# A change to a kernel

A Trainium2 kernel in raw Bass. Each change is traced through the code before it is run; then its result is given, and at the end why.

## The inputs

From the reference program:

~~~python
D_MODEL = 1024
BATCH = 1
SEQ = 256
DEPTH = 1
EPS = 1e-6
POOL_WINDOWS = (2, 4, 8, 16)
N_POOL_GROUPS = len(POOL_WINDOWS)
POOL_WIDTH = D_MODEL // 2
POOL_GC = POOL_WIDTH // N_POOL_GROUPS
HEAD_DIM = 64
N_Q_HEADS = (D_MODEL // 2) // HEAD_DIM
N_KV_HEADS = 2
GROUP = N_Q_HEADS // N_KV_HEADS
ATTN_WIDTH = N_Q_HEADS * HEAD_DIM
KV_WIDTH = N_KV_HEADS * HEAD_DIM
WINDOW = 128
BLOCK = 128
NEG_INF = -1e30
ROPE_THETA = 500000.0
ROT_DIM = HEAD_DIM // 4
N_BRANCHES = 2
GATE_WIDTH = N_BRANCHES * D_MODEL
IN_SPLITS = (POOL_WIDTH, POOL_WIDTH + ATTN_WIDTH, POOL_WIDTH + ATTN_WIDTH + KV_WIDTH,
             POOL_WIDTH + ATTN_WIDTH + 2 * KV_WIDTH)
IN_WIDTH = POOL_WIDTH + ATTN_WIDTH + 2 * KV_WIDTH + GATE_WIDTH
D_FF = 4 * D_MODEL
DEPTH_2 = 2
GRID_W = 64
CTX_LEN = 256
N_MIXERS = 3
FFN_HIDDEN = -(-8 * D_MODEL // (3 * 256)) * 256
CONV_WIDTH = 3
MLA_HEADS = D_MODEL // 64
MLA_Q_LORA = 3 * D_MODEL // 4
MLA_KV_LORA = D_MODEL // 4
MLA_NOPE = 64
MLA_ROPE = 32
def setup_inputs(seed=0):
    out = dict(first_inputs(seed))
    for name, value in second_inputs(seed + 1).items():
        if name != "x":
            out[name + "_2"] = value
    return out
def setup_inputs(seed=0):
    import zlib
    import numpy as np
    out = dict(_drawn_inputs(seed))
    spreads = {}
    factors = {'b_in': 3.151,
     'attn_sinks': 4.764,
     'ctx_2': 24.871,
     'norm_mix_g_2': 6.808,
     'norm_ffn_g_2': 64.0,
     'conv_b_2': 64.0,
     'mla_q_norm_g_2': 64.0,
     'mla_w_q_up_2': 10.459,
     'mla_kv_norm_g_2': 64.0,
     'mla_qn_nope_g_2': 64.0,
     'mla_qn_rope_g_2': 64.0,
     'mla_kn_nope_g_2': 64.0,
     'mla_kn_rope_g_2': 64.0,
     'c_ctx_2': 3.572,
     'mla_w_in_2': 2.849,
     'mla_w_kv_up_2': 2.822,
     'mla_w_out_2': 2.831}
    for name, (base, spread) in spreads.items():
        noise = np.random.default_rng([zlib.crc32(name.encode()), seed]).standard_normal(out[name].shape)
        drawn = base * np.exp(spread * noise) if base else spread * noise
        out[name] = jnp.asarray(drawn.astype(out[name].dtype))
    for name, factor in factors.items():
        out[name] = (out[name] * factor).astype(out[name].dtype)
    return out
~~~

## The kernel

This version passes the check below. Parts that the changes do not touch are left out, as marked.

~~~python
import contextlib
from collections import Counter
import concourse.bass as bass
import numpy as np
from concourse import mybir
P = 128
D = 1024
KT = D // P
SEQ = 256
NT = SEQ // P
CHUNK = 4096
COLS = 512
EPS = 1e-6
ALIGN = 512
POOL_WINDOWS = (2, 4, 8, 16)
POOL = 512
HEADS = 8
HD = 64
KVH = 2
IN_W = 3328
Q0, K0, V0, G0 = POOL, POOL + HEADS * HD, POOL + HEADS * HD + KVH * HD, POOL + HEADS * HD + 2 * KVH * HD
# ... lines 22 to 24 left out
GH = 4
NOPE, ROPE, VD = 64, 32, 64
QK = NOPE + ROPE
# ... lines 28 to 31 left out
SECTIONS = (
    ("w_in", 2, 4096), ("w_kv", 1, 2048), ("w_gates", 4, 4096), ("w_branch", 4, 4096), ("w_out", 2, 4096), ("mod_scale", 2, 4096),
    ("mlp", 24, 4096), ("mod_gate0", 2, 4096), ("conv_in", 8, 3072), ("conv_out", 2, 4096),
# ... lines 35 to 37 left out
    ("ffn1", 16, 4096), ("ffn1_half", 1, 2048),
)
def _stream():
    def weight(section, i, width=CHUNK):
        return (section, i, width, False)
# ... lines 43 to 51 stand in the diff
        out += [weight("conv_in", f, 3072)] + first[f:f + 1]
    out += [weight("conv_out", 0), weight("conv_out", 1)]
    out += [weight("ffn0_first", 0), mod("mod_gate1", 0), weight("ffn0_half", 0, 2048), mod("mod_gate1", 1)]
    second = [mod("mlp", 13), mod("mlp", 15), mod("mlp", 19), mod("mlp", 21)] + [mod("ffn0", 4 * i + 1) for i in range(4)]
    second += [mod("mod_gate2", 0), mod("mod_gate2", 1), mod("mod_gate3", 0), mod("mod_gate3_half", 0)]
    for i in range(4):
        for j, at in enumerate((0, 2, 3)):
            out += [weight("ffn0", 4 * i + at), second[3 * i + j]]
    out += [weight("ffn0", i) for i in (16, 17, 18)] + [weight("mla_in", i, KT * MLA_W) for i in (2, 0, 1)]
    out += [weight("mla_kv", 0, KVT * COLS), weight("mla_q", 0, QKT * GH * QK)]
    for g in range(1, MH // GH):
        out += [weight("mla_q", g, QKT * GH * QK), weight("mla_kv", g, KVT * COLS)]
    out += [weight("mla_out", 0), weight("mla_out", 1)] + [weight("ffn1", i) for i in range(16)] + [weight("ffn1_half", 0, 2048)]
    return out
STREAM = _stream()
WEIGHT_AT = [i for i, c in enumerate(STREAM) if not c[3]]
MOD_AT = [i for i, c in enumerate(STREAM) if c[3]]
WEIGHTS = len(WEIGHT_AT)
X_UPDATES = 16
FIRST_QUARTERS = [(j * CHUNK // 4, (j + 1) * CHUNK // 4) for j in range(4)]
UNITS_BEFORE_CONV = 2 * 3 + 2 + 2 * 4 + 8 + 2 + 8 + 4 + 4 * 12
UNITS_BEFORE_MLA = 218
COL_NAMES = (("g_mix", KT), ("g_mlp", KT), ("pool_scale", 4), ("norm_mix", 2 * KT), ("norm_ffn", 2 * KT),
             ("q_norm", QKT), ("kv_norm", KVT), ("conv_k0", KT), ("conv_k1", KT), ("conv_k2", KT), ("conv_b", KT),
             ("cond", 2 * KT), ("mod_b", 64))
COL, _at = {}, 0
# ... lines 78 to 95 left out
        self.n, self.turn, self.per = Counter(), None, {}
    def at(self, name, back=0):
        value = self.n[name] - back
        assert value >= 0, name
        if self.turn is not None and self.per.get(name):
            assert value > 0, name
            return self.turn * self.per[name] + value
        return value
    def step(self, name, k=1):
        self.n[name] += k
        return self.at(name)
# ... lines 107 to 115 left out
        self.turn, self.per = None, {}
def build(nc, a, out):
# ... lines 118 to 120 left out
    def at(name, shape, offset, dtype=f32):
        return nc.alloc_sbuf_tensor_at(name, shape, dtype, offset=base + offset)
    K = 1024
    raw = at("raw", [P, 2, CHUNK], 0)
    w_hi = at("w_hi", [P, 2, CHUNK], 32 * K, f32r)
    w_lo = at("w_lo", [P, 2, CHUNK], 64 * K, f32r)
    x = at("x", [P, NT, D], 96 * K)
    ACT0 = 104 * K
    act_parts = at("act_parts", [P, 2, 2, KT, SEQ], ACT0, f32r)
    act_hi, act_lo = act_parts[:, 0, :, :, :], act_parts[:, 1, :, :, :]
    XN0 = 136 * K
    xn = at("xn", [P, 2, D], XN0)
# ... lines 133 to 147 left out
    stat = at("stat", [P, 160], M1 + 6 * K + 64 + 512)
    coef = at("coef", [P, 4, KT, 2], M1 + 6 * K + 64 + 512 + 640)
    PH = -(-(M1 + 6 * K + 64 + 512 + 640 + 256) // ALIGN) * ALIGN
    END = nc.sbuf_usable_end - base
    assert PH + 48 * K <= END, (PH, END)
    proj = at("proj", [P, NT, IN_W], PH)
    w_pool = at("w_pool", [P, 4, P], PH + 26 * K)
    diff = at("diff", [P, 4, SEQ], PH + 28 * K)
    qT = at("qT", [HD, HEADS, SEQ], PH + 32 * K)
    g_post1 = at("g_post1", [P, D], PH + 32 * K)
# ... lines 158 to 160 left out
    ypool_hi = at("ypool_hi", [P, 4, SEQ], ACT0 + 8 * K, f32r)
    ypool_lo = at("ypool_lo", [P, 4, SEQ], ACT0 + 12 * K, f32r)
    yattn_hi = at("yattn_hi", [P, 4, SEQ], ACT0 + 24 * K, f32r)
    yattn_lo = at("yattn_lo", [P, 4, SEQ], ACT0 + 28 * K, f32r)
# ... lines 165 to 171 left out
    mlp = at("mlp", [P, NT, D], PH + 24 * K)
    h1 = at("h1", [P, 2, NT, COLS], PH + 32 * K)
# ... lines 174 to 219 left out
    def row(name, n):
        return rows[:, ROW[name]:ROW[name] + n]
    def table(name, n, parts=P, j=0):
        return tab[0:parts, TAB[name] + j:TAB[name] + j + n]
    ident = table("ident", P)
# ... lines 225 to 230 stand in the diff
    mod_ps = nc.alloc_psum_tensor("mod_ps", [P, COLS], f32)
    small = nc.alloc_psum_tensor("small", [P, COLS], f32)
    S = nc.alloc_semaphore
    loaded = [S("loaded0"), S("loaded1")]
    first_quarter_loaded = [S("first_quarter_loaded0"), S("first_quarter_loaded1"), S("first_quarter_loaded2")]
# ... lines 236 to 242 left out
    hi_ready = S("hi_ready")
    lo_ready = S("lo_ready")
# ... lines 245 to 248 left out
    post1_loaded = S("post1_loaded")
# ... lines 250 to 252 left out
    gemm_done = S("gemm_done")
    gemm_read = S("gemm_read")
    tr_done = S("tr_done")
    tr_read = S("tr_read")
# ... lines 257 to 264 left out
    ss_done = S("ss_done")
    root_ready = S("root_ready")
    rstd_ready = S("rstd_ready")
    xn_ready = S("xn_ready")
    norm_hi = S("norm_hi")
    norm_ready = S("norm_ready")
    x_ready = S("x_ready")
    dve_chain = S("dve_chain")
    gates_ready = S("gates_ready")
# ... lines 274 to 276 left out
    scores_done = S("scores_done")
    pv_done = S("pv_done")
    sink_in = S("sink_in")
    sink_exp = S("sink_exp")
# ... lines 281 to 286 stand in the diff
    h_hi = S("h_hi")
    h_lo = S("h_lo")
    pe_root = S("pe_root")
    pe_sum = S("pe_sum")
# ... lines 291 to 310 left out
        half = width // 2
        return [(h * half, (h + 1) * half) for h in range(2)]
    with nc.Block() as block:
        @block.sync
        def _(sp):
            def slot_free(at):
# ... lines 317 to 320 left out
                else:
                    sp.wait_ge(lo_ready, 2 * (WEIGHT_AT.index(at - 2) + 1))
            def load_mla_in(i, slot):
                first, second = (a["mla_in"][c].rearrange("p (k n) -> p k n", k=KT) for c in range(2))
# ... lines 325 to 327 left out
                elif i == 1:
                    cut = COLS - MLA_W
                    sp.dma_start(dst[:, :, 0:cut], first[:, :, MLA_W:COLS]).then_inc(loaded[slot], 16)
                    sp.dma_start(dst[:, :, cut:MLA_W], second[:, :, 0:MLA_W - cut]).then_inc(rest_loaded[0], 16)
                else:
                    cut = MLA_W - ROPE
                    sp.dma_start(dst[:, :, 0:cut], second[:, :, COLS - cut:COLS]).then_inc(loaded[slot], 16)
# ... lines 335 to 339 left out
            for i, (section, k, width, _) in enumerate(STREAM):
# ... lines 341 to 343 left out
                elif i == 0:
# ... lines 345 to 347 left out
                    sp.dma_start(proj[:, 1, 0:G0], spread_bias(0, G0)).then_inc(bias_loaded, 16)
# ... lines 349 to 351 left out
                if i == 1:
                    sp.dma_start(proj[:, 1, G0:IN_W], spread_bias(G0, IN_W)).then_inc(bias_rest_loaded, 16)
                    sp.dma_start(mask[:, :], a["mask"]).then_inc(bias_rest_loaded, 16)
                    sp.dma_start(w_pool[:, :, :], a["w_pool"].rearrange("g c d -> c g d")).then_inc(bias_rest_loaded, 16)
            for t in range(NT):
                sp.wait_ge(x_ready, X_UPDATES - NT + 1 + t)
# ... lines 358 to 360 left out
        def _(pool):
            def gate_bias(g, slots):
                src = a["mod_gate_b"][2 * g:2 * g + 2, :].rearrange("(o a) n -> o (a n)", o=1).to_broadcast([P, D])
                for k in slots:
                    pool.dma_start(gate[:, k, :], src).then_inc(gate_bias_loaded, 16)
            pool.wait_ge(gemm_done, UNITS_BEFORE_CONV)
            gate_bias(0, (0, 1))
            pool.wait_ge(x_ready, 8)
            gate_bias(1, (0, 1))
            pool.wait_ge(x_ready, 12)
            gate_bias(2, (0,))
            gate_bias(3, (1,))
            n = Count()
            def chained(ins):
                ins.then_inc(pe_chain, 1)
                pool.wait_ge(pe_chain, n.step("chain"))
            every = [P, 2 * NT, ROPE]
            pool.wait_ge(pe_rstd, 1)
            chained(pool.tensor_tensor(pe[:, :, :], pe[:, :, :],
                                       stat[:, RS + 8:RS + 12].rearrange("p (t o) -> p t o", o=1).to_broadcast(every), ALU.mult))
            chained(pool.tensor_tensor(pe[:, :, :], pe[:, :, :],
# ... lines 382 to 392 left out
            pool.wait_ge(gemm_done, UNITS_BEFORE_MLA)
            for tt in range(2 * NT):
                last = pool.tensor_copy(kg[:, tt, :, NOPE:QK], pe[:, tt:tt + 1, :].to_broadcast([P, GH, ROPE]))
            last.then_inc(pe_in_keys, 1)
            def turned_queries(g, t):
                def halves(ap, k):
# ... lines 399 to 401 left out
                src, tmp = qg[:, t, :, NOPE:QK], qr_t[:, t, :, :]
# ... lines 403 to 406 left out
                pool.tensor_tensor(src, src, tmp, ALU.add).then_inc(q_rotated, 1)
            def late_keys(g):
                pool.wait_ge(keys_recip, g + 1)
                for tt in range(NT, 2 * NT):
                    k = kg[:, tt, :, 0:NOPE]
                    rstd = stat[:, GQ + NT * GH + GH * tt:GQ + NT * GH + GH * tt + GH].rearrange("p (a o) -> p a o", o=1)
                    pool.tensor_tensor(k, k, rstd.to_broadcast([P, GH, NOPE]), ALU.mult).then_inc(late_keys_ready, 1)
# ... lines 414 to 421 left out
        def _(te):
            n = Count()
            def chunk():
                n.step("chunk")
                split_half(1)
                return (n.n["chunk"] - 1) % 2
            def split_half(back):
                te.wait_ge(lo_ready, 2 * n.at("chunk") - back)
            def weights(s, j0, j1):
                return w_hi[:, s, j0:j1], w_lo[:, s, j0:j1]
# ... lines 432 to 436 left out
            def unit():
                n.step("unit")
                if n.n["unit"] > rot["banks"]:
                    te.wait_ge(gemm_read, n.at("unit", rot["banks"]))
                return bank[(n.n["unit"] - 1 - rot["first"]) % rot["banks"]]
            def product(dst, terms, second=None, also=None, before_last=None, pauses=None):
                for j, ((sh, sl), (mh, ml)) in enumerate(terms):
                    for signal, value in (pauses or {}).get(j, ()):
                        te.wait_ge(signal, value)
                    if before_last and j == len(terms) - 1:
                        before_last()
                    if j == second:
                        split_half(0)
                        if also:
                            also()
                    te.matmul(dst, sh, mh, start=(j == 0), stop=False)
                    te.matmul(dst, sh, ml, start=False, stop=False)
                    last = te.matmul(dst, sl, mh, start=False, stop=(j == len(terms) - 1))
                return last
# ... lines 456 to 463 left out
            def act_rows(tt, k):
                t = slice((tt % NT) * P, (tt % NT + 1) * P)
                return act_hi[:, tt // NT, k, t], act_lo[:, tt // NT, k, t]
            def turn(pieces):
                n.step("tr")
                if n.n["tr"] > 2:
                    te.wait_ge(tr_read, n.at("tr", 2))
                dst = turned[(n.n["tr"] - 1) % 2]
                for j, src in enumerate(pieces):
                    m = src.shape[-1]
                    last = te.transpose(dst[0:m, j * P:(j + 1) * P], src, ident)
                last.then_inc(tr_done, 1)
            def turn_rows(buf):
                te.wait_ge(xn_ready, n.step("xn"))
                for half in range(2):
                    turn([xn[:, buf, (4 * half + j) * P:(4 * half + j + 1) * P] for j in range(4)])
            def mod_product(j, of):
                m = n.step("mod")
                at, slot = MOD_AT[m - 1] // 2, MOD_AT[m - 1] % 2
                te.wait_ge(loaded[slot], 16 * (at + 1))
                if m == 1:
                    te.wait_ge(cond_ready, 1)
                if j == 0 and n.n["batch"]:
                    te.wait_ge(mod_row_ready, n.at("batch"))
                if j == of - 1:
                    n.step("batch")
                for k in range(KT):
                    q = 32 * (k % 4)
                    last = te.matmul(mod_ps[q:q + 32, :], cond[:, k, 6 - 2 * j:38 - 2 * j], raw[:, slot, k * COLS:(k + 1) * COLS],
                                     start=(j == 0 and k < 4), stop=(j == of - 1 and k >= 4))
                last.then_inc(mod_done, 1)
# ... lines 495 to 535 left out
            def rows_chunk():
                s = chunk()
                for t in range(NT):
                    b = unit()
                    product(b[:, :], [(act_rows(t, k), weights(s, k * COLS, (k + 1) * COLS)) for k in range(KT)],
                            second=4 if t == 0 else None).then_inc(gemm_done, 1)
# ... lines 542 to 548 left out
            def scores(u):
# ... lines 550 to 552 left out
                for e in range(2):
                    last = te.matmul(b[:, e * nk:(e + 1) * nk], qT[:, 2 * p + e, t * P:(t + 1) * P], kT[:, p // 2, 0:nk],
                                     start=True, stop=True)
                last.then_inc(gemm_done, 1)
# ... lines 557 to 559 left out
            def values(u, tr):
# ... lines 561 to 563 left out
                te.wait_ge(tr_read, tr)
                for e in range(2):
                    for j in range(t + 1):
                        last = te.matmul(small[:, (2 * p + e) * HD:(2 * p + e + 1) * HD], pT[:, u % 2, e * (t + 1) + j, :],
                                         proj[:, j, V0 + (p // 2) * HD:V0 + (p // 2 + 1) * HD], start=(j == 0), stop=(j == t))
                last.then_inc(pv_done, 1)
# ... lines 570 to 577 left out
            te.wait_ge(tr_read, n.at("tr"))
# ... lines 579 to 581 left out
            for pair in range(2):
                b = unit()
                for g in (2 * pair, 2 * pair + 1):
                    last = te.matmul(b[:, (g % 2) * SEQ:(g % 2 + 1) * SEQ], w_pool[:, g, :], diff[:, g, :], start=True, stop=True)
                last.then_inc(gemm_done, 1)
            for u in range(2, 4):
                scores(u)
            rows_chunk()
            attend(0)
            for u in range(4, 8):
# ... lines 592 to 629 stand in the diff
            def down():
                s = chunk()
                for t in range(NT):
                    b = unit()
                    product(b[:, :], [((h1_hi[:, j, t * P:(t + 1) * P], h1_lo[:, j, t * P:(t + 1) * P]),
                                       weights(s, j * COLS, (j + 1) * COLS)) for j in range(8)],
                            second=4 if t == 0 else None, also=hidden_split).then_inc(gemm_done, 1)
# ... lines 637 to 644 stand in the diff
                    turn_rows(0)
                down()
                if i == 1:
                    mod_turn()
                if i == 2:
                    turn_rows(1)
# ... lines 651 to 657 left out
            def conv_in():
                s = chunk()
                for part in (1, 2, 0):
                    b = unit()
                    product(b[:, :].rearrange("p (s t) -> p s t", s=2), [(w, moving(k)) for k, w in enumerate(conv_weights(s, part))],
                            second=5 if part == 1 else None).then_inc(gemm_done, 1)
            rotation(3)
            mod_product(0, 2)
            te.wait_ge(norm_ready, n.step("norm", 4))
            s = chunk()
            for j, part in enumerate((1, 2, 0)):
                b = unit()
                product(b[:, SEQ:2 * SEQ], [(w, (act_hi[:, 1, k, :], act_lo[:, 1, k, :])) for k, w in enumerate(conv_weights(s, part))],
                        second=5 if part == 1 else None)
                if j < 2:
                    turn_rows(j)
            te.wait_ge(norm_ready, n.step("norm", 4))
            for j, part in enumerate((1, 2, 0)):
                product(bank[j][:, 0:SEQ], [(w, (act_hi[:, 0, k, :], act_lo[:, 0, k, :])) for k, w in enumerate(conv_weights(s, part))]
                        ).then_inc(gemm_done, 1)
# ... lines 678 to 893 left out
            def o_rows(first=False):
                s = chunk()
                for t in range(NT):
# ... lines 897 to 899 left out
                    product(b[:, :], [((o_hi[:, k, q], o_lo[:, (k + 2) % KT, q]), weights(s, k * COLS, (k + 1) * COLS)) for k in range(KT)],
                            second=4 if t == 0 else None).then_inc(gemm_done, 1)
# ... lines 902 to 905 left out
            te.wait_ge(norm_ready, n.step("norm", 4))
# ... lines 907 to 913 left out
            def down1(p, kts, since):
                te.wait_ge(hidden_ready, n.at("hidden", since))
                s = chunk()
                for t in range(NT):
                    for cb in range(2):
                        b = unit()
                        product(b[:, :], [((h3_hi[:, p, k, t * P:(t + 1) * P], h3_lo[:, p, k, t * P:(t + 1) * P]),
                                           weights(s, (kts * cb + k) * COLS, (kts * cb + k + 1) * COLS)) for k in range(kts)],
                                second=0 if cb == 1 and t == 0 else None).then_inc(gemm_done, 1)
# ... lines 923 to 936 left out
        def _(act):
            n = Count()
            def split(width=CHUNK, rest=None, halves=(0, 1)):
                if 0 in halves:
                    n.step("split")
                c = n.n["split"]
                if c > WEIGHTS:
                    return
                assert STREAM[WEIGHT_AT[c - 1]][2] == width, (c, width)
                s, at = (c - 1) % 2, WEIGHT_AT[c - 1]
                turns = 16 * (at // 2 + 1)
                if n.turn is not None:
                    turns = n.turn * (8 * n.per["split"]) + turns
                act.wait_ge(loaded[at % 2], turns)
                if rest is not None:
                    act.wait_ge(rest_loaded[rest], 16)
                if n.n["unit"]:
                    act.wait_ge(gemm_done, n.at("unit"))
                for first, end in [halves_of(width)[k] for k in halves]:
                    part = slice(first, end)
# ... lines 957 to 963 stand in the diff
                    act.activation(junk, src, ACT.Square, accum_out=stat[:, SS + k:SS + k + 1]).then_inc(ss_done, 1)
                    n.step("ss")
# ... lines 966 to 972 stand in the diff
                n.step("xn")
            def scaled_hi(dsts):
                for dst in dsts:
                    n.step("tr")
                    n.step("scaled")
                    act.wait_ge(tr_read, n.at("tr"))
# ... lines 979 to 981 left out
            def plain_hi(dst):
                n.step("tr")
                act.wait_ge(tr_done, n.at("tr"))
                k = (n.n["tr"] - 1) % 2
                width = int(np.prod(dst.shape[1:]))
                act.activation(dst, turned[k][:, 0:width].rearrange("p (a b) -> p a b", a=dst.shape[1]), ACT.Copy).then_inc(tr_hi, 1)
            def act_dst(hi, q, half, t):
                return hi[:, q, 4 * half:4 * half + 4, t * P:(t + 1) * P]
            def mod_copy(mods):
# ... lines 991 to 995 left out
                act.wait_ge(mod_done, n.step("mod", mods))
# ... lines 997 to 1004 left out
            def first_quarter(j):
                act.wait_ge(first_quarter_loaded[j] if j < 3 else loaded[0], 16)
                first, end = FIRST_QUARTERS[j]
                act.activation(w_hi[:, 0, first:end], raw[:, 0, first:end], ACT.Copy).then_inc(hi_ready if j % 2 else first_hi, 1)
# ... lines 1009 to 1024 left out
            def gates_sigmoid(k):
                split()
                for t in range(NT):
                    act.wait_ge(gemm_read, n.step("unit"))
                    g = proj[:, t, G0 + k * COLS:G0 + (k + 1) * COLS]
                    act.activation(g, g, ACT.Sigmoid).then_inc(gates_ready, 1)
            def exps(u):
# ... lines 1032 to 1036 left out
                for e in range(2):
                    last = act.activation(prob[:, u % 4, e, 0:nk], score[:, u % 2, e, 0:nk], ACT.Exp,
                                          bias=stat[:, NM + 2 * u + e:NM + 2 * u + e + 1],
                                          accum_out=stat[:, LS + 2 * u + e:LS + 2 * u + e + 1])
                last.then_inc(probs_ready, 1)
# ... lines 1042 to 1053 left out
            for pair in range(2):
                act.wait_ge(gemm_read, n.step("unit"))
                act.activation(ypool_hi[:, 2 * pair:2 * pair + 2, :], diff[:, 2 * pair:2 * pair + 2, :], ACT.Copy).then_inc(pool_hi, 1)
# ... lines 1057 to 1065 left out
            act.wait_ge(gemm_done, n.at("unit"))
            act.dma_start(g_post1[:, :], a["g_mix_post"].rearrange("(o n) -> o n", o=1).to_broadcast([P, D])).then_inc(post1_loaded, 16)
            split()
            n.step("unit", 4)
            for t in range(NT):
                plain_hi(yattn_hi[:, 0:4, t * P:(t + 1) * P])
# ... lines 1072 to 1105 stand in the diff
            rot = {"first": 0}
            def square_hidden(k):
                split()
                for pair in range(2):
                    if n.n["square"] >= 4:
                        act.wait_ge(hidden_ready, n.at("square", 3))
                    for e in range(2):
                        first_part(h1[:, k, pair, e * SEQ:(e + 1) * SEQ])
# ... lines 1114 to 1116 left out
            def mlp_turn(i):
# ... lines 1118 to 1123 left out
                if i == 2:
                    act.wait_ge(ctx_loaded, 16)
                    roots([(ctx[:, t, :], xn[:, t, :], t) for t in range(NT)], D)
                    for t in range(NT):
                        rows_out(xn[:, t, :], ctx[:, t, :], t)
                    high(1, 0)
                split(CHUNK if i < 3 else 3072)
                n.step("unit", 2)
                if i == 1:
                    mod_turned()
                if i == 2:
# ... lines 1135 to 1145 stand in the diff
            rows_out(xn[:, 1, :], x[:, 1, :], 1)
            high(0, 0)
            high(0, 1)
            split(3072)
            act.wait_ge(tr_done, n.at("tr"))
# ... lines 1151 to 1165 left out
            def norm_both(ahead):
                def root(tt):
                    act.wait_ge(x_ready, n.step("x"))
                    roots([(res(tt), junk[:, :], tt)], D)
                def high(t):
                    scaled_hi([act_dst(act_hi, 0, half, t) for half in range(2)])
# ... lines 1172 to 1371 left out
        def _(ve):
            n = Count()
            def chained(ins):
                ins.then_inc(dve_chain, 1)
                ve.wait_ge(dve_chain, n.step("chain"))
            def split(width=CHUNK, halves=(0, 1)):
                if 0 in halves:
                    n.step("split")
                if n.n["split"] > WEIGHTS:
                    return
                s, at = (n.n["split"] - 1) % 2, WEIGHT_AT[n.n["split"] - 1]
                for half in halves:
                    first, end = halves_of(width)[half]
                    part = slice(first, end)
                    ve.wait_ge(hi_ready, 2 * n.at("split") - 1 + half)
                    ve.tensor_tensor(w_lo[:, s, part], raw[:, at % 2, part], w_hi[:, s, part].bitcast(f32),
                                     ALU.subtract).then_inc(lo_ready, 1)
# ... lines 1389 to 1391 left out
            def unit():
                ve.wait_ge(gemm_done, n.step("unit"))
                return bank[(n.n["unit"] - 1 - rot["first"]) % rot["banks"]]
            def recips(ks):
                for k in ks:
                    ve.wait_ge(root_ready, n.step("root"))
                    ve.reciprocal(stat[:, RS + k:RS + k + 1], stat[:, RT + k:RT + k + 1]).then_inc(rstd_ready, 1)
                    n.step("rstd")
# ... lines 1400 to 1429 left out
            def plain_rows(hi, lo):
                n.step("tr")
                ve.wait_ge(tr_hi, n.step("tr_hi"))
                b = (n.n["tr"] - 1) % 2
                m, w = lo.shape[1], lo.shape[2]
                ve.tensor_tensor(lo, turned[b][:, 0:m * w].rearrange("p (a b) -> p a b", a=m), hi.bitcast(f32),
                                 ALU.subtract).then_inc(tr_read, 1)
            def act_dst(buf, q, half, t):
                return buf[:, q, 4 * half:4 * half + 4, t * P:(t + 1) * P]
            def gain_cols(name, j, m):
                return col(name, j, m).rearrange("p (a o) -> p a o", o=1)
            def gained(name, t):
                return [(gain_cols(name, 4 * half, 4), None, act_dst(act_hi, 0, half, t), act_dst(act_lo, 0, half, t)) for half in range(2)]
# ... lines 1443 to 1463 left out
            def post_norm(src, g, t):
                recips([t])
                ve.wait_ge(rstd_ready, n.at("rstd"))
                chained(ve.scalar_tensor_tensor(src, src, stat[:, RS + t:RS + t + 1], g[:, :], ALU.mult, ALU.mult))
                ve.tensor_tensor(x[:, t, :], x[:, t, :], src, ALU.add).then_inc(x_ready, 1)
                n.step("x")
# ... lines 1470 to 1527 left out
            ve.tensor_copy(kT[:, :, :], turned[(n.n["tr"] - 1) % 2][0:HD, :].rearrange("p (j t) -> p j t", j=KVH)).then_inc(tr_read, 1)
            gates_bias(1)
            def maxima(u):
# ... lines 1531 to 1537 left out
                ve.scalar_tensor_tensor(sc, b[:, 0:2 * nk].rearrange("p (e k) -> p e k", e=2), HD ** -0.5, seen,
                                        ALU.mult, ALU.add).then_inc(gemm_read, 1)
# ... lines 1540 to 1543 left out
            def probs_out(first):
                t = first // 4
                ve.wait_ge(negmax_ready, first + 4)
                ve.tensor_tensor(stat[:, ES + 8 * t:ES + 8 * t + 8], row("sinks", HEADS), stat[:, NM + 8 * t:NM + 8 * t + 8],
                                 ALU.add).then_inc(sink_in, 1)
                for u in range(first, first + 4):
# ... lines 1550 to 1553 left out
                    ve.tensor_copy(pT[:, u % 2, 0:m, :], turned[(n.n["tr"] - 1) % 2][:, 0:m * P].rearrange("p (a b) -> p a b", a=m)
                                   ).then_inc(tr_read, 1)
# ... lines 1556 to 1573 left out
            for pair in range(2):
                g = slice(2 * pair, 2 * pair + 2)
                ve.wait_ge(pool_hi, pair + 1)
                ve.tensor_tensor(ypool_lo[:, g, :], diff[:, g, :], ypool_hi[:, g, :].bitcast(f32), ALU.subtract).then_inc(pool_lo, 1)
            gates_bias(2)
            probs_out(0)
            for u in range(4, 8):
# ... lines 1581 to 1622 stand in the diff
                b = unit()
                ve.wait_ge(part_copied, n.step("part"))
                ve.tensor_tensor(dst, dst, b[:, SEQ:2 * SEQ], ALU.add).then_inc(gemm_read, 1)
            def rectify(i, k):
# ... lines 1627 to 1640 left out
            def down_rows(cb, width=CHUNK):
                split(width)
                for t in range(NT):
                    b = unit()
                    dst = mlp[:, t, cb * COLS:(cb + 1) * COLS]
                    ve.tensor_tensor(dst, b[:, :], dst, ALU.add).then_inc(gemm_read, 1)
# ... lines 1647 to 1702 left out
            def add_gated(tt, cb, g, last):
# ... lines 1704 to 1708 left out
                ins = ve.tensor_tensor(r, r, gated[:, k, :], ALU.add)
# ... lines 1710 to 1901 left out
                    ve.tensor_copy(prT[:, u % 4, :, :], turned[(n.n["tr"] - 1) % 2][:, :].rearrange("p (a b) -> p a b", a=4)).then_inc(tr_read, 1)
# ... lines 1903 to 2036 left out
    mlp = []
    up, down = _blocks(v["w_up"][0]), v["w_down"][0]
# ... lines 2039 to 2068 left out
    for name, n, width in SECTIONS:
# ... lines 2070 to 2098 left out
~~~

## The check

Each version is built for the chip and then run in the instruction-level simulator with its race detector on. The run must end, and the outputs must be finite and agree with the reference within bounds. A version can fail by a data race, a semaphore race, a deadlock, NaN or inf, wrong values, a read of memory that it has not written, or a refusal by the build. The simulator fills memory that was never written with NaN and refuses most reads of bytes that still belong to an earlier tile. The race detector takes semaphore waits and drains, with what follows from them, as order. Queue order serves between TensorE's matmuls and transposes, except in the row-tile case below; on another engine it does not order a compute instruction's write after an earlier compute instruction's read, whatever the distance. It also counts as data races, when nothing orders them, two engines on one PSUM bank and 32-partition quadrant, reads included; two matmuls from different row tiles of one tiling mode into one bank and quadrant; and two Pool instructions in which different Q7 cores both read or both write the same 16 partitions, the cores being counted from each operand's start partition. A wait on an engine's compute instruction covers its earlier compute instructions. Most reads of SBUF or PSUM bytes last written under another tensor's name are refused, padding included.

## Change 1, to the kernel above

~~~diff
--- before.py
+++ after.py
@@ -43,9 +43,10 @@
     def mod(section, i):
         return (section, i, CHUNK, True)
     out = [weight("w_in", 0), weight("w_in", 1), weight("w_kv", 0, 2048)] + [weight("w_gates", i) for i in range(4)]
-    out += [weight("w_branch", 0), mod("w_branch", 1), weight("w_branch", 2), mod("w_branch", 3), weight("w_out", 0), weight("w_out", 1)]
-    out += [mod("mod_scale", 0), weight("mlp", 0), mod("mod_scale", 1)] + [weight("mlp", j) for j in (2, 4, 5)]
-    for i in range(1, 4):
+    out += [weight("w_branch", 0), weight("w_branch", 2), weight("w_out", 0), weight("w_out", 1)]
+    out += [weight("mlp", 0), mod("w_branch", 1), weight("mlp", 2), weight("mlp", 4), mod("w_branch", 3), weight("mlp", 5)]
+    out += [weight("mlp", 6), mod("mod_scale", 0), weight("mlp", 8), weight("mlp", 10), mod("mod_scale", 1), weight("mlp", 11)]
+    for i in range(2, 4):
         out += [weight("mlp", 6 * i + j) for j in (0, 2, 4, 5)]
     first = [mod("mod_gate0", 0), mod("mod_gate0", 1), mod("mlp", 1), mod("mlp", 3), mod("mlp", 7), mod("mlp", 9)]
     for f in range(KT):
@@ -225,6 +226,7 @@
     SS, RT, RS = 0, 16, 32
     NM, LS, ES, RD = 48, 64, 80, 96
     MX, NSINK, EPSC, UNREAD = 112, 120, 128, 132
+    HALF_SS, HALF_MS, FF_SS, FF_MS, FF_EPS = 134, 136, 138, 140, 142
     GQ = 0
     bank = [nc.alloc_psum_tensor(f"bank{i}", [P, COLS], f32) for i in range(4)]
     turned = [nc.alloc_psum_tensor(f"turned{i}", [P, COLS], f32) for i in range(2)]
@@ -281,6 +283,11 @@
     pool_hi = S("pool_hi")
     pool_lo = S("pool_lo")
     merged_ready = S("merged_ready")
+    mix_squared = S("mix_squared")
+    half_mean = S("half_mean")
+    x_half_ready = S("x_half_ready")
+    x_squared = S("x_squared")
+    ff_eps_ready = S("ff_eps_ready")
     h_ready = S("h_ready")
     hidden_ready = S("hidden_ready")
     silu_ready = S("silu_ready")
@@ -592,38 +599,79 @@
                 scores(u)
             rows_chunk()
             attend(4)
-            def branch(hi, lo):
-                s = chunk()
-                for cb in range(2):
-                    for t in range(NT):
-                        b = unit()
-                        product(b[:, :], [((hi[:, k, t * P:(t + 1) * P], lo[:, k, t * P:(t + 1) * P]),
-                                           weights(s, (4 * cb + k) * COLS, (4 * cb + k + 1) * COLS)) for k in range(4)],
-                                second=0 if cb == 1 and t == 0 else None).then_inc(gemm_done, 1)
-            mod_product(0, 4)
+            def branch_unit(s, hi, lo, cb, t):
+                b = unit()
+                product(b[:, :], [((hi[:, k, t * P:(t + 1) * P], lo[:, k, t * P:(t + 1) * P]),
+                                   weights(s, (4 * cb + k) * COLS, (4 * cb + k + 1) * COLS)) for k in range(4)],
+                        second=0 if cb == 1 and t == 0 else None).then_inc(gemm_done, 1)
+            def turn_merged(half, t):
+                te.wait_ge(merged_ready, 2 * t + half + 1)
+                turn([proj[:, t, G0 + (4 * half + j) * P:G0 + (4 * half + j + 1) * P] for j in range(4)])
+                return n.n["tr"]
+            def mix_unit(s, t, merged, second=None):
+                b = unit()
+                product(b[:, :], [(act_rows(t, k), weights(s, k * COLS, (k + 1) * COLS)) for k in range(KT)], second=second,
+                        pauses={0: [(tr_read, merged[0])], 4: [(tr_read, merged[1])]}).then_inc(gemm_done, 1)
             te.wait_ge(pool_lo, 2)
-            branch(ypool_hi, ypool_lo)
+            s = chunk()
+            branch_unit(s, ypool_hi, ypool_lo, 0, 0)
             te.wait_ge(small_read, n.at("small"))
             for t in range(NT):
                 turn([proj[:, t, j * P:(j + 1) * P] for j in range(4)])
-            mod_product(1, 4)
-            te.wait_ge(tr_read, n.at("tr"))
-            branch(yattn_hi, yattn_lo)
-            for half in range(2):
-                for t in range(NT):
-                    te.wait_ge(merged_ready, 2 * half + t + 1)
-                    turn([proj[:, t, G0 + (4 * half + j) * P:G0 + (4 * half + j + 1) * P] for j in range(4)])
-            te.wait_ge(tr_read, n.at("tr"))
-            rows_chunk()
-            rows_chunk()
-            mod_product(2, 4)
-            turn_rows(0)
-            mod_product(3, 4)
-            turn_rows(1)
-            def up(first=False):
+            values_turned = n.n["tr"]
+            for cb, t in ((1, 0), (0, 1), (1, 1)):
+                branch_unit(s, ypool_hi, ypool_lo, cb, t)
+            te.wait_ge(tr_read, values_turned)
+            s = chunk()
+            for cb, t in ((0, 0), (1, 0), (0, 1)):
+                branch_unit(s, yattn_hi, yattn_lo, cb, t)
+            first_half = turn_merged(0, 0)
+            branch_unit(s, yattn_hi, yattn_lo, 1, 1)
+            s_mix0 = chunk()
+            merged_rows = [(first_half, turn_merged(1, 0))]
+            mix_unit(s_mix0, 0, merged_rows[0], 4)
+            merged_rows.append((turn_merged(0, 1), turn_merged(1, 1)))
+            s_mix1 = chunk()
+            mix_unit(s_mix1, 0, merged_rows[0], 4)
+            mix_unit(s_mix0, 1, merged_rows[1])
+            def turn_x(t):
+                for half in range(2):
+                    te.wait_ge(x_half_ready, 2 * t + half + 1)
+                    turn([x[:, t, (4 * half + j) * P:(4 * half + j + 1) * P] for j in range(4)])
+            turn_x(0)
+            mix_unit(s_mix1, 1, merged_rows[1])
+            def first_up():
+                c = n.step("chunk")
+                s = (c - 1) % 2
+                units = []
+                def tokens(t):
+                    before = n.n["norm"]
+                    n.step("norm", 2)
+                    for f in range(4):
+                        if t == 0:
+                            units.append(unit())
+                            te.wait_ge(mix_squared, f + 1)
+                        for j in range(KT):
+                            if f == 0 and j in (0, 4):
+                                te.wait_ge(norm_ready, before + 1 + j // 4)
+                                te.wait_ge(hi_ready, 2 * c - 1 + j // 4)
+                            te.matmul(units[f][:, :].rearrange("p (a t) -> p a t", a=2)[:, :, t * P:(t + 1) * P],
+                                      w_hi[:, s, j * COLS + f * P:j * COLS + (f + 1) * P], act_parts[:, :, 0, j, t * P:(t + 1) * P],
+                                      start=(t == j == 0), stop=False)
+                tokens(0)
+                mod_product(0, 4)
+                turn_x(1)
+                tokens(1)
+                for f in range(4):
+                    for j in range(KT):
+                        if f == 0 and j in (0, 4):
+                            te.wait_ge(lo_ready, 2 * c - 1 + j // 4)
+                        last = te.matmul(units[f][:, 0:SEQ], w_lo[:, s, j * COLS + f * P:j * COLS + (f + 1) * P], act_hi[:, 0, j, :],
+                                         start=False, stop=(j == KT - 1))
+                    last.then_inc(gemm_done, 1)
+                n.step("hidden", 2)
+            def up():
                 s = chunk()
-                if first:
-                    te.wait_ge(norm_ready, n.step("norm", 4))
                 for f in range(4):
                     product_parts([weights(s, j * COLS + f * P, j * COLS + (f + 1) * P) for j in range(KT)], second=4 if f == 0 else None)
                 n.step("hidden", 2)
@@ -637,8 +685,15 @@
             def hidden_split():
                 te.wait_ge(hidden_ready, n.at("hidden"))
             def mlp_turn(i):
-                up(i == 0)
+                if i:
+                    if i == 1:
+                        mod_product(2, 4)
+                    up()
+                else:
+                    first_up()
                 up()
+                if i < 2:
+                    mod_product(2 * i + 1, 4)
                 te.wait_ge(hidden_ready, n.at("hidden", 2))
                 down()
                 if i == 2:
@@ -957,7 +1012,7 @@
                     act.activation(w_hi[:, s, part], raw[:, at % 2, part], ACT.Copy).then_inc(hi_ready, 1)
             def fetch_root_table():
                 act.activation(stat[:, UNREAD:UNREAD + 1], stat[:, EPSC:EPSC + 1], ACT.Sqrt)
-            def roots(sources, width):
+            def roots(sources, width, eps=EPSC):
                 for src, junk, k in sources:
                     if n.n["ss"]:
                         act.wait_ge(ss_done, n.at("ss"))
@@ -966,7 +1021,7 @@
                 act.wait_ge(ss_done, n.at("ss"))
                 for src, junk, k in sources:
                     act.activation(stat[:, RT + k:RT + k + 1], stat[:, SS + k:SS + k + 1], ACT.Sqrt,
-                                   bias=stat[:, EPSC:EPSC + 1], scale=1.0 / width).then_inc(root_ready, 1)
+                                   bias=stat[:, eps:eps + 1], scale=1.0 / width).then_inc(root_ready, 1)
             def rows_out(dst, src, k):
                 act.wait_ge(rstd_ready, n.step("rstd"))
                 act.activation(dst, src, ACT.Copy, scale=stat[:, RS + k:RS + k + 1]).then_inc(xn_ready, 1)
@@ -1072,34 +1127,46 @@
             split()
             n.step("unit", 4)
             for half in range(2):
-                for t in range(NT):
-                    plain_hi(act_dst(act_hi, 0, half, t))
+                plain_hi(act_dst(act_hi, 0, half, 0))
             split()
-            n.step("unit", 2)
-            split()
-            n.step("unit", 2)
-            def root_before(src, scratch, t):
+            for half in range(2):
+                plain_hi(act_dst(act_hi, 0, half, 1))
+            def mlp_root(t):
                 act.wait_ge(gemm_read, n.at("unit", 1 - t))
-                roots([(src(t), scratch, t)], D)
+                act.wait_ge(ff_eps_ready, 1)
+                roots([(mlp[:, t, :], h1[:, 0, :, :].rearrange("p a b -> p (a b)"), t)], D, eps=FF_EPS + t)
                 n.step("rstd")
             def root_after(t):
                 act.wait_ge(x_ready, n.step("x"))
                 roots([(x[:, t, :], xn[:, t, :], t)], D)
             def high(q, t):
                 scaled_hi([act_dst(act_hi, q, half, t) for half in range(2)])
-            def mixed(t):
-                return proj[:, t, 0:D]
-            diff_rows = diff[:, :, :].rearrange("p a b -> p (a b)")
-            root_before(mixed, diff_rows, 0)
-            root_after(0)
-            root_before(mixed, diff_rows, 1)
-            rows_out(xn[:, 0, :], x[:, 0, :], 0)
-            root_after(1)
+            def mixed_square(cb, t):
+                act.wait_ge(gemm_done, n.step("unit"))
+                act.wait_ge(ss_done, n.at("ss"))
+                at = SS + t if cb else HALF_SS + t
+                act.activation(diff[:, 2 * cb:2 * cb + 2, :].rearrange("p a b -> p (a b)"), bank[(n.n["unit"] - 1) % 4][:, :], ACT.Square,
+                               accum_out=stat[:, at:at + 1]).then_inc(mix_squared, 1)
+                act.wait_ge(mix_squared, n.step("mixed"))
+            def mixed_root(t):
+                act.wait_ge(half_mean, t + 1)
+                act.activation(stat[:, RT + t:RT + t + 1], stat[:, SS + t:SS + t + 1], ACT.Sqrt,
+                               bias=stat[:, HALF_MS + t:HALF_MS + t + 1], scale=1.0 / D).then_inc(root_ready, 1)
+                n.step("rstd")
+            mixed_square(0, 0)
+            mixed_square(1, 0)
+            mixed_root(0)
+            high(0, 0)
+            mixed_square(0, 1)
+            split()
+            mixed_square(1, 1)
+            mixed_root(1)
+            high(0, 1)
+            for t in range(NT):
+                act.wait_ge(x_ready, n.step("x"))
+                act.activation(xn[:, t, :], x[:, t, :], ACT.Square, accum_out=stat[:, FF_SS + t:FF_SS + t + 1]).then_inc(x_squared, 1)
             act.dma_start(ctx[:, :, :], a["ctx"].rearrange("(t p) d -> p t d", p=P)).then_inc(ctx_loaded, 16)
             act.dma_start(g_post2[:, :], a["g_mlp_post"].rearrange("(o n) -> o n", o=1).to_broadcast([P, D])).then_inc(post2_loaded, 16)
-            rows_out(xn[:, 1, :], x[:, 1, :], 1)
-            high(0, 0)
-            high(0, 1)
             def first_part(dst):
                 act.wait_ge(gemm_done, n.step("unit"))
                 act.activation(dst, bank[(n.n["unit"] - 1 - rot["first"]) % 4][:, 0:SEQ], ACT.Copy).then_inc(part_copied, 1)
@@ -1135,11 +1202,8 @@
                     high(1, 1)
             for i in range(4):
                 mlp_turn(i)
-            def mlp_rows(t):
-                return mlp[:, t, :]
-            h1_rows = h1[:, 0, :, :].rearrange("p a b -> p (a b)")
-            root_before(mlp_rows, h1_rows, 0)
-            root_before(mlp_rows, h1_rows, 1)
+            mlp_root(0)
+            mlp_root(1)
             root_after(0)
             rows_out(xn[:, 0, :], x[:, 0, :], 0)
             root_after(1)
@@ -1581,42 +1645,67 @@
                 maxima(u)
             gates_bias(3)
             probs_out(4)
-            def branch(g0, first):
-                split()
-                for cb in range(2):
-                    for t in range(NT):
-                        b = unit()
-                        g = proj[:, t, g0 + cb * COLS:g0 + (cb + 1) * COLS]
-                        ve.wait_ge(gates_ready, 2 * (first + cb) + t + 1)
-                        ve.tensor_tensor(g, g, b[:, :], ALU.mult).then_inc(gemm_read, 1)
-                        if first:
-                            ve.wait_ge(gemm_read, n.at("unit"))
-                            m = proj[:, t, G0 + cb * COLS:G0 + (cb + 1) * COLS]
-                            ve.tensor_tensor(m, m, g, ALU.add).then_inc(merged_ready, 1)
-            branch(G0, 0)
+            def branch_rows(g0, first, cb, t):
+                b = unit()
+                g = proj[:, t, g0 + cb * COLS:g0 + (cb + 1) * COLS]
+                ve.wait_ge(gates_ready, 2 * (first + cb) + t + 1)
+                ve.tensor_tensor(g, g, b[:, :], ALU.mult).then_inc(gemm_read, 1)
+                if first:
+                    ve.wait_ge(gemm_read, n.at("unit"))
+                    m = proj[:, t, G0 + cb * COLS:G0 + (cb + 1) * COLS]
+                    ve.tensor_tensor(m, m, g, ALU.add).then_inc(merged_ready, 1)
+            def merged_low(half, t):
+                plain_rows(act_dst(act_hi, 0, half, t), act_dst(act_lo, 0, half, t))
+            split()
             for t in range(NT):
                 plain_rows(yattn_hi[:, 0:4, t * P:(t + 1) * P], yattn_lo[:, 0:4, t * P:(t + 1) * P])
-            branch(G0 + D, 2)
+            for t in range(NT):
+                for cb in range(2):
+                    branch_rows(G0, 0, cb, t)
+            split(halves=(0,))
+            branch_rows(G0 + D, 2, 0, 0)
+            split(halves=(1,))
+            branch_rows(G0 + D, 2, 1, 0)
+            merged_low(0, 0)
+            branch_rows(G0 + D, 2, 0, 1)
+            merged_low(1, 0)
+            branch_rows(G0 + D, 2, 1, 1)
+            split()
             for half in range(2):
-                for t in range(NT):
-                    plain_rows(act_dst(act_hi, 0, half, t), act_dst(act_lo, 0, half, t))
+                merged_low(half, 1)
+            ve.wait_ge(post1_loaded, 16)
             def mixed_rows(cb, t):
                 b = unit()
-                ve.tensor_copy(proj[:, t, cb * COLS:(cb + 1) * COLS], b[:, :]).then_inc(gemm_read, 1)
+                part = slice(cb * COLS, (cb + 1) * COLS)
+                ve.tensor_tensor(proj[:, t, part], b[:, :], g_post1[:, part], ALU.mult).then_inc(gemm_read, 1)
+                if not cb:
+                    ve.wait_ge(mix_squared, 2 * t + 1)
+                    ve.tensor_scalar(stat[:, HALF_MS + t:HALF_MS + t + 1], stat[:, HALF_SS + t:HALF_SS + t + 1], 1.0 / D, EPS,
+                                     ALU.mult, ALU.add).then_inc(half_mean, 1)
+            def mixed_added(t):
+                recips([t])
+                ve.wait_ge(rstd_ready, n.at("rstd"))
                 ve.wait_ge(gemm_read, n.at("unit"))
+                for half in range(2):
+                    part = slice(half * COLS, (half + 1) * COLS)
+                    last = ve.scalar_tensor_tensor(x[:, t, part], proj[:, t, part], stat[:, RS + t:RS + t + 1], x[:, t, part],
+                                                   ALU.mult, ALU.add).then_inc(x_half_ready, 1)
+                ve.wait_ge(x_half_ready, 2 * t + 2)
+                ve.tensor_copy(stat[:, UNREAD:UNREAD + 1], stat[:, RS + t:RS + t + 1]).then_inc(x_ready, 1)
+                n.step("x")
+            mixed_rows(0, 0)
+            mixed_rows(1, 0)
+            mixed_added(0)
+            scaled_rows(gained("g_mlp", 0))
+            mixed_rows(0, 1)
             split()
-            for t in range(NT):
-                mixed_rows(0, t)
-            split()
-            ve.wait_ge(post1_loaded, 16)
-            mixed_rows(1, 0)
-            post_norm(proj[:, 0, 0:D], g_post1, 0)
             mixed_rows(1, 1)
-            recips([0])
-            post_norm(proj[:, 1, 0:D], g_post1, 1)
-            recips([1])
-            scaled_rows(gained("g_mlp", 0))
+            mixed_added(1)
             scaled_rows(gained("g_mlp", 1))
+            ve.wait_ge(x_squared, NT)
+            means = stat[:, FF_MS:FF_MS + NT]
+            chained(ve.tensor_scalar(means, stat[:, FF_SS:FF_SS + NT], 1.0 / D, EPS, ALU.mult, ALU.add))
+            ve.scalar_tensor_tensor(stat[:, FF_EPS:FF_EPS + NT], means, EPS, means, ALU.mult, ALU.mult).then_inc(ff_eps_ready, 1)
             ve.memset(mlp[:, :, :], 0.0).then_inc(dve_chain, 1)
             ve.wait_ge(dve_chain, n.step("chain"))
             def both_parts(dst):
~~~

### Trace

1. Hunks in diff order.
   - `_stream`: mods `w_branch` 1, 3 and `mod_scale` 0, 1 move later, among the mlp weights. Touches raw slots, `loaded`, `mod_done`.
   - stat columns 134 to 143 get names; five new semaphores.
   - TensorE: branch, merged turns, mix units by token, `first_up` with open groups in four banks, moved `mod_product` calls.
   - ScalarE: `roots` takes `eps`; `mixed_square` reads mix banks into `diff`; `mixed_root`; `x_squared`; `mlp_root`.
   - VectorE: token-major `branch_rows`, `merged_low`, `mixed_rows` multiplying by `g_post1`, `mixed_added`, FF eps.

2. Stream. Old positions: 7 items, then 7 to 18, then 12 more, 31 in all. New positions: wb0 7, wb2 8, wo0 9, wo1 10, mlp0 11, mod 12, mlp2 13, mlp4 14, mod 15, mlp5 16, mlp6 17, mod 18, mlp8 19, mlp10 20, mod 21, mlp11 22, then 8 to 30. That is 31 again. TensorE takes the mods in `first_up` (12), after the second up (15), before mlp6's up (18), and after mlp8's up (21). Position 14 must follow mod 12, and that product precedes down(mlp4). Position 17 must follow mod 15, whose product precedes up(mlp6). The order agrees. Four products still precede `mod_turn` at i = 1.

3. Weight slots. Chunks are numbered wb0 = 8 (slot 1), wb2 = 9 (0), wo0 = 10 (1), wo1 = 11 (0), mlp0 = 12 (1). Is `s_mix0` overwritten before `mix_unit(s_mix0, 1, ...)`? ScalarE's split of chunk 12 follows `mixed_square(0, 1)`, the third mix unit, and waits `gemm_done` at that unit. The third unit on TensorE is exactly `mix_unit(s_mix0, 1, merged_rows[1])`. The slot is free by then.

4. Branch order. TensorE runs wb0 as (cb,t) = (0,0),(1,0),(0,1),(1,1). VectorE's `for t ... for cb` gives the same. wb2 also agrees. `merged_ready` reaches 1, 2, 3, 4 for (0,0),(1,0),(0,1),(1,1), and `turn_merged` waits `2 * t + half + 1`, the matching values. The `gates_ready` wait `2 * (first + cb) + t + 1` keeps its meaning.

5. Could this stretch hang? VectorE's low half of chunk 10 needs ScalarE's split after the yattn turns and wb0's four units. All of those are issued before TensorE needs chunk 10. `merged_low(0, 0)` needs the turn after the third wb2 unit, whose bank was freed by wb0's reads. `turn_merged(0, 1)` needs `tr_read` of the turn two back, `merged_low(0, 0)`, and `merged_ready` 3, both reachable. Chunk 11's split on ScalarE waits for wb2's fourth unit, issued before the mix. No cycle is visible.

6. Merged parts. `act_parts` is 32 KiB: hi q0 at 0 to 8, hi q1 8 to 16, lo q0 16 to 24, lo q1 24 to 32. The ypool tensors occupy 8 to 16 and the yattn tensors 24 to 32. Merged writes go to q0 only, so they may overlap the remaining wb2 products safely.

7. Mix units: who reads each bank? On VectorE, `mixed_rows` does `b = unit()`, which waits only `gemm_done`, then `ve.tensor_tensor(proj[:, t, part], b[:, :], g_post1[:, part], ALU.mult).then_inc(gemm_read, 1)`. On ScalarE, `mixed_square` waits `gemm_done` at its own next unit and `ss_done`, then squares `bank[(n.n["unit"] - 1) % 4][:, :]`. First trip: let u be the number of the first mix unit. Both engines wait `gemm_done >= u` and both read that unit's whole bank, 128 partitions by 512 columns.

8. Does anything order the two reads? ScalarE's `ss_done` value is from earlier norms, none of which follows VectorE's read. There is no `gemm_read` wait in `mixed_square`. VectorE waits `mix_squared, 2 * t + 1` only after its read of the bank, for the `HALF_SS` operand. Before the read its latest waits are `tr_hi` of the merged turns and `post1_loaded`, all earlier than the square on ScalarE. So neither read waits for the other. TensorE's later `te.wait_ge(mix_squared, f + 1)` protects the bank against its own rewrite, not against VectorE.

9. Is it really one bank? VectorE's index is `(n.n["unit"] - 1 - rot["first"]) % rot["banks"]`; ScalarE's uses four banks from first 0, and `rot = {"first": 0}` is set there just after. For the square to give a right mean, both must name the same bank. The PSUM page of the Trainium skill says ScalarE-read with VectorE-read on one bank and quadrant collides, whether or not the bytes are the same, and the check counts reads too. By contrast `both_parts` waits `part_copied` before its bank read, which is an order `mixed_rows` lacks.

10. Do the later trips escape? For cb = 1, t = 0, VectorE has waited `mix_squared` 1, which orders it after the first square only; ScalarE's second square waits `mix_squared` 1 and `gemm_done`. The second bank is read by both, unordered. The same holds for units 3 and 4: `mixed_rows(1, 1)` has waited `mix_squared` 3, not 4.

11. Remaining places, briefly. `mixed_root` waits `half_mean`, which follows the first half's square, and its own `SS` column is closed by the wait in `mixed_square`; cb 0 plus cb 1 gives a full mean with EPS inside `HALF_MS`. The FF eps is EPS times (mean + EPS), consistent with the post-norm folded into one root. Columns end at 143 of 160. In `first_up` the four open groups sit in separate banks, start only at `t == j == 0`, and later columns find clear bits and overwrite; `mod_ps` is another bank. VectorE's added write of `UNREAD` may meet `fetch_root_table` on ScalarE; its call places are left out.

12. Weighing. Slots, counts and arithmetic close on the printed lines. The shared bank reads of step 8 have no ordering wait on any schedule, beginning with the first mix unit, ahead of anything suspected in step 11. The `UNREAD` overlap would be of the same kind. The forecast is a data race: ScalarE and VectorE reading one PSUM bank unordered.

Verdict before the run: it fails with a data race (chance of passing: 4 in 100).

### Result

The version failed with a data race.

~~~text
PsumBankConflict: PSUM bank conflict (core 0): DVE READ(bank2) and the earlier Activation READ(bank2) both use PSUM bank 2, partitions 0-31, and nothing orders them: the earlier instruction is Activation instruction #74 and engine DVE is only synchronized with Activation instructions through #73.
Prior Instruction I-7618 : ACT Activation wait:S[ss_done]>=2 out=[dt.float32@diff_70_set:[[1024, 128], [1, 512]], dt.float32@stat_66_set+134:[[160, 128], [1, 1]]] in=[dt.float32@bank2_set:[[512, 128], [1, 512]], 0, 1, 0] func=ActivationFunctionType.Square  update:S[mix_squared]++1
Current Instruction I-9119 : DVE TensorTensor wait:S[gemm_done]>=35 out=[dt.float32@proj_68_set:[[6656, 128], [1, 512]]] in=[dt.float32@bank2_set:[[512, 128], [1, 512]], dt.float32@g_post1_72_set:[[1024, 128], [1, 512]]] op=AluOpType.mult  update:S[gemm_read]++1
~~~

## Trying a fix

Steps 7 to 10 found it: DVE I-9119, the product in `mixed_rows` waiting `gemm_done` 35, and Activation I-7618, the `mixed_square`, both read bank2 unordered. Each product needs its own square's `mix_squared` count, `2 * t + cb + 1`, before the read, covering all four units.

~~~diff
--- before.py
+++ after.py
@@ -1677,8 +1677,8 @@
             def mixed_rows(cb, t):
                 b = unit()
+                ve.wait_ge(mix_squared, 2 * t + cb + 1)
                 part = slice(cb * COLS, (cb + 1) * COLS)
                 ve.tensor_tensor(proj[:, t, part], b[:, :], g_post1[:, part], ALU.mult).then_inc(gemm_read, 1)
                 if not cb:
-                    ve.wait_ge(mix_squared, 2 * t + 1)
                     ve.tensor_scalar(stat[:, HALF_MS + t:HALF_MS + t + 1], stat[:, HALF_SS + t:HALF_SS + t + 1], 1.0 / D, EPS,
                                      ALU.mult, ALU.add).then_inc(half_mean, 1)
~~~

The squares run in the order (0,0), (1,0), (0,1), (1,1), so counts 1 to 4 match and every bank read on VectorE follows its square. The new wait closes no cycle: the third square needs `high(0, 0)`, whose VectorE part stands before `mixed_rows(0, 1)`, and the fourth needs only the split of chunk 12 and its unit. The remaining risk is a second race hidden so far, in `first_up`, the stat columns or the moved mod products, partly in left-out lines. Chance of passing: 77 in 100.

The patched version passed the check.

The run confirms that the added order clears the reported conflict without a deadlock and with values in bounds; the patched version was not run on a chip. It cures the fault and gives up only the overlap of each square with its product. The forecast's "the fourth needs only the split of chunk 12 and its unit" is too narrow: `mixed_square` also waits `ss_done`. TensorE's `te.wait_ge(mix_squared, f + 1)` now looks redundant.

## Why change 1 failed

The rule stands in the check and on the PSUM page of the Trainium skill: two engines may not use one bank and quadrant unordered, reads included. Before the change only VectorE's `tensor_copy` read these banks, and ScalarE's root took `proj` after `gemm_read`. A chip is exposed too: overlapping reads there raise `PSUM_COLLISION`, and the readers mostly get wrong data.

The trace in hindsight. Steps 7 to 10 decided it and hold.

Step 11 is false in "EPS times (mean + EPS)": `means` already holds mean + EPS, and the instruction computes (means * EPS) * means, so the value is EPS * (mean + EPS)^2.

The failing run stopped at the first pair, so it did not report step 10's later pairs; the patched version orders all four. Step 11's doubt on `UNREAD` rested on left-out call places. The patched version keeps that VectorE copy and passed, so the check found no race on it.

To carry over. When a change makes a second engine access a PSUM bank and 32-partition quadrant that another engine already reads or writes, check that waits, direct or through other engines, put one access after the other's completion. Here the shared `gemm_done` wait orders neither read after the other, and VectorE's wait on `mix_squared` after its own read is too late for that read.
